# A change to a kernel

A Trainium2 kernel in raw Bass for eight cores. Each change is traced through the code before it is run; then its result is given, and at the end why.

## The inputs

From the reference program:

~~~python
D_MODEL = 1024
BATCH = 8
SEQ = 4096
DEPTH = 1
HEAD_DIM = 64
GRID_W = 64
NA_HEADS = 8
NA_WIN_ROWS = 8
NA_WIN_COLS = 16
NA_QBLOCK_COLS = 16
NA_KBLOCK_COLS = 32
DIL_GROUPS = ((128, 1), (512, 4), (2048, 16))
DIL_HEADS_PER_GROUP = 4
DIL_HEADS = DIL_HEADS_PER_GROUP * len(DIL_GROUPS)
NA_WIDTH = NA_HEADS * HEAD_DIM
DIL_WIDTH = DIL_HEADS * HEAD_DIM
DIL_OUT_WIDTH = DIL_HEADS_PER_GROUP * HEAD_DIM
IN_WIDTHS = (NA_WIDTH, NA_WIDTH, NA_WIDTH, DIL_WIDTH, DIL_WIDTH, DIL_WIDTH, D_MODEL, D_MODEL)
IN_WIDTH = sum(IN_WIDTHS)
D_FF = 4 * D_MODEL
PLE_DIM = 256
ROPE_THETA = 10000.0
RMS_EPS = 1e-6
NEG_INF = -1e30
def setup_inputs(seed: int = 0) -> dict:
    key = jax.random.key(seed)
    ks = jax.random.split(key, 20)
    f32 = jnp.float32
    def nrm(k, shape, fan_in):
        return jax.random.normal(k, shape, f32) * (fan_in ** -0.5)
    def gain(k, shape):
        return 1.0 + 0.01 * jax.random.normal(k, shape, f32)
    return {
        "x": jax.random.normal(ks[0], (BATCH, SEQ, D_MODEL), f32),
        "p": jax.random.normal(ks[1], (DEPTH, BATCH, SEQ, PLE_DIM), f32),
        "positions": (jnp.arange(SEQ, dtype=jnp.int32)[None, :]
                      + jax.random.randint(ks[2], (BATCH, 1), 0, 1024, dtype=jnp.int32)),
        "g_mix": gain(ks[3], (DEPTH, D_MODEL)),
        "w_in": nrm(ks[4], (DEPTH, D_MODEL, IN_WIDTH), D_MODEL),
        "rpb": 0.02 * jax.random.normal(ks[5], (DEPTH, NA_HEADS, 2 * NA_WIN_ROWS - 1, 2 * NA_WIN_COLS - 1), f32),
        "w_branch_na": nrm(ks[6], (DEPTH, NA_WIDTH, D_MODEL), NA_WIDTH),
        "w_branch_dil": nrm(ks[7], (DEPTH, DIL_OUT_WIDTH, D_MODEL), DIL_OUT_WIDTH),
        "w_out": nrm(ks[8], (DEPTH, D_MODEL, D_MODEL), D_MODEL),
        "g_mlp": gain(ks[9], (DEPTH, D_MODEL)),
        "w_up": nrm(ks[10], (DEPTH, D_MODEL, D_FF), D_MODEL),
        "w_down": nrm(ks[11], (DEPTH, D_FF, D_MODEL), D_FF),
        "g_ple": gain(ks[12], (DEPTH, D_MODEL)),
        "w_ple_gate": nrm(ks[13], (DEPTH, D_MODEL, D_MODEL), D_MODEL),
        "w_ple_proj": nrm(ks[14], (DEPTH, PLE_DIM, D_MODEL), PLE_DIM),
        "g_final": gain(ks[15], (D_MODEL,)),
    }
~~~

## The kernel

This version passes the check below. Parts that the changes do not touch are left out, as marked.

~~~python
import numpy as np
import ml_dtypes
from contextlib import ExitStack
import concourse.bass as bass
import concourse.mybir as mybir
from concourse.bass_utils import run_bass_kernel_spmd
F32 = mybir.dt.float32
BF16 = mybir.dt.bfloat16
I32 = mybir.dt.int32
ALU = mybir.AluOpType
AF = mybir.ActivationFunctionType
SEQ = 4096
# ... lines 13 to 15 left out
PI_SAFE = 3.1415925
TWO_PI = 6.283185307179586
CW1 = 6.28125
CW2 = TWO_PI - CW1
DILS = (1, 4, 16)
DIL_ORDER = (2, 1, 0)
NA_TAB = 736
N_NA = 32
# ... lines 24 to 30 stand in the diff
ENGINES = ("pe", "act", "dve", "pool", "sp")
class Sem:
    def __init__(self, handle, at):
        self.handle, self.n, self.at = handle, 0, at
    def up(self, *keys, by=1):
        self.n += by
        for k in keys:
            self.at[k] = (self.handle, self.n)
        return self.handle
class Waiter:
    def __init__(self, e, at):
        self.e, self.at, self.seen = e, at, {}
    def wait_ge(self, *key):
        if key not in self.at:
            return
        sem, n = self.at[key]
        if self.seen.get(sem.num, 0) < n:
            self.e.wait_ge(sem, n)
            self.seen[sem.num] = n
class Ring:
    def __init__(self, name, count, at):
        self.name, self.count, self.at, self.n, self.last = name, count, at, 0, {}
    def take(self, w, *value):
        i = self.n % self.count
        self.n += 1
        if i in self.last:
            w.wait_ge("free", self.name, *self.last[i])
        self.last[i] = value
        self.at["held", self.name, value] = i
        return i
    def held(self, *value):
        return self.at.get(("held", self.name, value), 0)
def _blk(w):
    K, N = w.shape
    return np.ascontiguousarray(w.reshape(K // 128, 128, N // 128, 128).transpose(2, 1, 0, 3))
def _prep_shared(inp):
    f32 = np.float32
    w_in = np.asarray(inp["w_in"][0], f32)
    sh = {}
    wD = np.empty((6, 128, 8, 384), f32)
    for P in range(2):
        for k, g in enumerate(DIL_ORDER):
            h0 = 4 * g + 2 * P
            lo, hi = np.arange(32), 32 + np.arange(32)
            half = [np.concatenate([base + 64 * h + part for base in (1536, 2304) for h in (h0, h0 + 1)]) for part in (lo, hi)]
            cols = np.concatenate(half + [3072 + 64 * h0 + np.arange(128)])
            wD[3 * P + k] = w_in[:, cols].reshape(8, 128, 384).transpose(1, 0, 2)
    sh["wD"] = wD.reshape(6, 128, 8 * 384)
    wN = np.empty((4, 128, 8, 256), f32)
    for pi in range(4):
        cols = np.concatenate([128 * pi + np.arange(128), 512 + 128 * pi + np.arange(128)])
        wN[pi] = w_in[:, cols].reshape(8, 128, 256).transpose(1, 0, 2)
    sh["wN"] = wN.reshape(4, 128, 8 * 256)
    sh["wNV"] = np.ascontiguousarray(w_in[:, 1024:1536].reshape(8, 128, 512).transpose(1, 0, 2).reshape(128, 4096))
# ... lines 85 to 89 left out
    def rows(w, s, hf):
# ... lines 91 to 108 left out
    tab = np.empty((8, 128, 4, NA_TAB), f32)
    for i in range(4):
        kc = (8 + 16 * i + np.arange(16)) % 64 if i < 3 else np.concatenate([np.arange(8), np.arange(56, 64)])
        qc = 16 * i + np.arange(32) if i < 3 else np.concatenate([np.arange(16), np.arange(48, 64)])
        cs = np.clip(qc - 8, 0, 48)[None, :]
# ... lines 114 to 127 left out
    half = 32
    invf = (f32(10000.0) ** (-(np.arange(half, dtype=f32)) / f32(half))).astype(f32)
    cst = np.zeros((128, 4), f32)
# ... lines 131 to 173 left out
def unit(dc):
    u = dc // 8
    return u, u // 3, DIL_ORDER[u % 3], dc % 8
def spread(ap, d, n):
    if d == 1:
        return ap[:, 512 * n:512 * n + 512]
    if d == 4:
        return ap.rearrange("p (j r) -> p r j", r=4)[:, n // 2, 512 * (n % 2):512 * (n % 2) + 512]
    return ap.rearrange("p (j r) -> p r j", r=16)[:, 2 * n:2 * n + 2, :]
def build_program(at):
    nc = bass.Bass("TRN2", target_bir_lowering=False)
    def din(name, shape, dt):
        return nc.dram_tensor(name, list(shape), dt, kind="ExternalInput").ap()
    x_d = din("x", [SEQ, D], F32)
    p_d = din("p", [SEQ, 256], F32)
    pos_d = din("pos", [1, SEQ], I32)
    cst_d = din("cst", [128, 4], F32)
    identb_d = din("ident_bf", [128, 128], BF16)
    dmask_d = din("dmask", [128, 1024], BF16)
    wD_d = din("wD", [6, 128, 3072], F32)
    wN_d = din("wN", [4, 128, 2048], F32)
    wNV_d = din("wNV", [128, 4096], F32)
    wS_d = din("wS", [N_LOADS, 128, 4096], F32)
    wA_d = din("wA", [128, 4096], F32)
    wB_d = din("wB", [128, 2048], F32)
    wPP_d = din("wPP", [128, 2048], F32)
    grows_d = din("grows", [4, D], F32)
    rpbx_d = din("rpbx", [8, 128, 4 * NA_TAB], F32)
    out_d = nc.dram_tensor("out", [SEQ, D], F32, kind="ExternalOutput").ap()
    wSb_d = nc.dram_tensor("wSb", [N_LOADS, 128, 4096], BF16).ap()
# ... lines 204 to 210 stand in the diff
        def sb(stack, name, shape, dt):
            return stack.enter_context(nc.sbuf_tensor("s_" + name, list(shape), dt))
        def sem(name):
            return Sem(es.enter_context(nc.semaphore(name)), at)
        banks = [es.enter_context(nc.psum_tensor(f"bank{i}", [128, 512], F32)) for i in range(8)]
        ptr_b = banks[7][:, :].bitcast(BF16)
        identb = sb(es, "identb", [128, 128], BF16)
        cst = sb(es, "cst", [128, 4], F32)
        dmask = sb(es, "dmask", [128, 1024], BF16)
        mhalf = sb(es, "mhalf", [128, 1], F32)
        with ExitStack() as mix:
            aT = sb(mix, "aT", [128, 8, SEQ], BF16)
# ... lines 223 to 225 left out
            with ExitStack() as phn:
# ... lines 227 to 238 left out
                pad = sb(phn, "bias_pad", [128, 2 * 4 * NA_TAB], F32)
                wqk = [sb(phn, f"wqk{i}", [128, 8, 256], BF16) for i in range(2)]
# ... lines 241 to 263 stand in the diff
        wA = sb(es, "wA", [128, 4, 1024], BF16)
        wB = sb(es, "wB", [128, 2, 1024], BF16)
# ... lines 266 to 281 left out
        const_in = sem("const_in")
        pos_in = sem("pos_in")
        x_in = [sem(f"x_in{i}") for i in range(3)]
        wqk_in = [sem(f"wqk_in{i}") for i in range(2)]
        wv_in = sem("wv_in")
        bias_in = [sem(f"bias_in{i}") for i in range(2)]
# ... lines 288 to 297 stand in the diff
        aT_out = sem("aT_out")
        aTg_in = sem("aTg_in")
        yg_in = sem("yg_in")
        pb_in = sem("pb_in")
        h_in = [sem(f"h_in{i}") for i in range(2)]
        grow_in = sem("grow_in")
        out_done = sem("out_done")
        pe_done = sem("pe_done")
        act_done = sem("act_done")
        dve_done = sem("dve_done")
        pool_done = sem("pool_done")
# ... lines 309 to 318 left out
        osr = [Ring(f"os{i}", 2, at) for i in range(2)]
        rcr = Ring("recip", 2, at)
# ... lines 321 to 328 stand in the diff
        ps = Ring("ps", 7, at)
        psT = Ring("psT", 1, at)
# ... lines 331 to 335 left out
        def sp_program():
# ... lines 337 to 342 left out
            def load_norm_x(t):
                if t < NT:
                    i = xr.take(w, t)
                    e.dma_start(out=xb[i][:], in_=x_d[t * 128:(t + 1) * 128, :]).then_inc(x_in[i].up(("x", t), by=16), 16)
            def keep_aT(f):
                for j in range(4):
                    w.wait_ge("aT", 4 * f + j)
# ... lines 350 to 368 stand in the diff
                        w.wait_ge("biased", 32 * (p - 2) + 31, hi)
                if p == 1:
                    for j in range(2):
                        w.wait_ge("an", NT - 1 - j)
                        w.wait_ge("square", NT - 1 - j)
                        w.wait_ge("free", "an", NT - 1 - j)
                for hi in range(2):
                    e.dma_start(out=bias[p % 2][:, hi], in_=rpbx_d[2 * p + hi].rearrange("p (i c) -> p i c", i=4)).then_inc(
                        bias_in[p % 2].up(("bias", p), by=16), 16)
# ... lines 378 to 387 left out
            def keep_y(*value):
                if value[0] == "na":
                    ft, n = divmod(value[1], 8)
                else:
                    _, P, _, n = unit(value[1])
# ... lines 393 to 396 left out
                e.dma_start(out=y_d[n][:, ft, :], in_=yst[i][:]).then_inc(yst_out[i].up(("free", "yst") + value, by=16), 16)
            def load_cs(dc):
                if dc < N_DIL:
# ... lines 400 to 460 stand in the diff
                w.wait_ge("end", 3, en)
            w.wait_ge("aT_kept", NG - 1)
# ... lines 463 to 465 left out
            e.dma_start(out=grow[:], in_=grows_d[1:4, :].partition_broadcast(128)).then_inc(grow_in.up(("grow",), by=16), 16)
# ... lines 467 to 505 left out
        def pool_program():
            e = nc.gpsimd
            w = Waiter(e, at)
            e.memset(mhalf[:], -0.5).then_inc(pool_done.up(("mhalf",)), 1)
# ... lines 510 to 517 stand in the diff
                if t < NT:
                    w.wait_ge("square", t)
                    e.tensor_scalar(out=ss[:, t:t + 1], in0=ss[:, t:t + 1], scalar1=1e-6, scalar2=None, op0=ALU.add).then_inc(
# ... lines 521 to 525 left out
            def scale_y(value, src):
# ... lines 527 to 529 left out
                for hi in range(2):
# ... lines 531 to 536 left out
                    e.tensor_tensor(out=yst[i][rows, :], in0=src[hi][rows, :], in1=recip[j][rows, :], op=ALU.mult).then_inc(
                        pool_done.up(*keys), 1)
                settle()
            def convert(l):
                e.dma_start(out=wSb_d[l], in_=wS_d[l]).then_inc(conv_in.up(("conv", l), by=16), 16)
            def load_wdl(u):
                if u < 6:
# ... lines 544 to 562 stand in the diff
                    for j in range(4):
                        w.wait_ge("aT", 4 * n + j)
                src = aT[:, :, n * 512:(n + 1) * 512].rearrange("p k (r c) -> p k r c", r=8)
                dst = aTb[abk.held(n)][:, :, i, :].rearrange("p k (r c) -> p k r c", r=8)
                if i < 3:
                    e.tensor_copy(out=dst, in_=src[:, :, :, 8 + 16 * i:24 + 16 * i]).then_inc(pool_done.up(("aTb", n, i)), 1)
                else:
                    e.tensor_copy(out=dst[:, :, :, 0:8], in_=src[:, :, :, 0:8]).then_inc(pool_done.up(), 1)
# ... lines 571 to 576 stand in the diff
                        norm_rstd(4 * (m + 1) + i + 2)
                    if m < 8:
# ... lines 579 to 587 left out
                    convert((m - 9) // 2)
# ... lines 589 to 606 stand in the diff
                if dc == N_DIL:
                    convert(23)
                if dc >= DLAG + 2 and unit(dc - DLAG - 2)[2] == 0:
                    _, _, _, n = unit(dc - DLAG - 2)
# ... lines 611 to 633 left out
                    e.tensor_tensor(out=mxT[:, c, :], in0=mm_[mmr.held("na", g, c)][:], in1=mm_[mmr.held("dl", g, c)][:], op=ALU.add).then_inc(
                        pool_done.up(("mxT", g, c), ("free", "mm", "na", g, c), ("free", "mm", "dl", g, c)), 1)
# ... lines 636 to 659 left out
        def pe_program():
# ... lines 661 to 717 left out
            def na_pv(s_):
# ... lines 719 to 728 left out
                for hi in range(2):
# ... lines 730 to 745 left out
                    if keys:
                        m.then_inc(pe_done.up(*keys), 1)
            def dproj(half, dc):
                u, P, g, n = unit(dc)
# ... lines 750 to 756 stand in the diff
                u, P, g, n = unit(dc)
                d = DILS[g]
                bps = SEQ // d // 128
                bk = banks[PJ + pj.take(w, "dV", dc)]
                w.wait_ge("wdl", u)
                for b4 in range(4):
                    nb = 4 * n + b4
                    sl = tsl(nb // bps + d * (nb % bps) * 128, 128, d)
# ... lines 765 to 791 stand in the diff
                u, P, g, n = unit(dc)
                first, width, pieces = dil_pieces(g, n, hs)
# ... lines 794 to 800 left out
                for hi in range(2):
                    bk = banks[OB + ob.held("dil", dc, hi)]
# ... lines 803 to 819 left out
            for m in range(N_NA + NLAG + 1):
                for i in range(4):
# ... lines 822 to 831 left out
                    if m < 7:
# ... lines 833 to 851 stand in the diff
            for en in ("act", "dve", "pool"):
# ... lines 853 to 857 left out
            def transposes(key, kind, g, tt):
                psT.take(w, key, g, tt)
                w.wait_ge("cn", kind, g, tt)
                src = cn[cnr.held(kind, g, tt)]
# ... lines 862 to 900 left out
            def up(g):
                for fc in range(32):
                    wu, l = slot("U", g, fc // 4, "p (o k j) -> p o k j", o=4, k=8)
                    bk = banks[ps.take(w, "up", g, fc)]
                    for tt in range(4):
                        w.wait_ge("cT", "c", g, tt)
                    for kc in range(8):
                        m = e.matmul(bk[:, :], lhsT=wu[:, fc % 4, kc, :], rhs=cT[:, kc, :], start=(kc == 0), stop=(kc == 7))
                    m.then_inc(pe_done.up(("up", g, fc), ("slot_read", l), ("up_end", g)), 1)
# ... lines 910 to 968 left out
        def act_program():
# ... lines 970 to 993 left out
            def na_exp(s_):
                c, i = divmod(s_, 4)
                first, width, pieces = na_pieces(c % 8)
                j = ptr.take(w, "na", s_)
                w.wait_ge("biased", s_, 0)
                w.wait_ge("biased", s_, 1)
                e.activation(out=PT[j][:, :, 0:width], in_=bz[bzr.held(s_)][:, :, 0:width], func=AF.Exp).then_inc(
# ... lines 1001 to 1008 stand in the diff
            def reciprocal(value, src, ready):
                i = rcr.take(w, *value)
                for hi in (1, 0):
                    w.wait_ge(*ready, hi)
                    e.activation(out=recip[i][64 * hi:64 * hi + 64, :], in_=src[hi][64 - 64 * hi:128 - 64 * hi, :], func=AF.Ln).then_inc(
# ... lines 1014 to 1031 stand in the diff
                if dc < 6:
                    w.wait_ge("vd_ones", dc)
                e.copy(out=vd[i][:, :, :].rearrange("p b (g j) -> p b g j", g=3)[:, :, 0:3:2, :],
                       in_=banks[PJ + pj.held("dV", dc)][:, :].rearrange("p (b h j) -> p b h j", b=4, h=2)).then_inc(
                    act_done.up(("vd", dc), ("free", "pj", "dV", dc)), 1)
            def dil_exp(x):
                dc, hs = divmod(x, 2)
                u, P, g, n = unit(dc)
                first, width, pieces = dil_pieces(g, n, hs)
# ... lines 1041 to 1061 left out
            for m in range(N_NA + NLAG + 1):
                for i in range(4):
# ... lines 1064 to 1072 left out
                    if m < 7:
                        if i % 2:
                            norm_out(4 * (m + 1) + i)
# ... lines 1076 to 1094 stand in the diff
                    if hs == 0 and 0 <= a - 1 < N_DIL and unit(a - 1)[2] == 0:
                        n = unit(a - 1)[3]
# ... lines 1097 to 1171 left out
        def dve_program():
# ... lines 1173 to 1195 left out
            def v_out_(n, i):
                w.wait_ge("projV", n, i)
                w.wait_ge("vst_ones", n % 2)
                w.wait_ge("V_kept", n - 2)
# ... lines 1200 to 1202 left out
            def na_bias(s_):
                c, i = divmod(s_, 4)
                p, n = divmod(c, 8)
# ... lines 1206 to 1213 stand in the diff
                                           in1=bias[p % 2][:, hi, i, first:first + width], op0=ALU.mult, op1=ALU.add).then_inc(
                        dve_done.up(("biased", s_, hi), ("free", "sc", "na", s_, hi)), 1)
            def na_out(c):
                i = osr[0].take(w, "na", c)
# ... lines 1218 to 1246 stand in the diff
                src = banks[PJ + pj.held("AB", dc, half)]
                w.wait_ge("dproj", dc, half)
                w.wait_ge("cs", dc)
                e.tensor_tensor(out=tt_[i][:, 0, :], in0=src[:, :], in1=cs[j][:, 0, :], op=ALU.mult).then_inc(dve_done.up(), 1)
                keys = [("t", dc, half), ("free", "pj", "AB", dc, half)]
# ... lines 1252 to 1254 left out
            def dil_mask(x):
                dc, hs = divmod(x, 2)
                u, P, g, n = unit(dc)
# ... lines 1258 to 1263 left out
            def add_acc(dc):
                u, P, g, n = unit(dc)
                for hi in range(2):
# ... lines 1267 to 1269 left out
                    e.tensor_tensor(out=a, in0=banks[OB + ob.held("dil", dc, hi)][:, :], in1=a, op=ALU.add).then_inc(
# ... lines 1271 to 1274 left out
                if t in (1, 3):
                    norm_out(t - 1)
# ... lines 1277 to 1286 stand in the diff
                        v_out_(m - 1, i)
                    if m < 7:
                        norm(4 * (m + 1) + i + 1)
                        if i % 2 == 0:
# ... lines 1291 to 1302 stand in the diff
                    a = dc - DLAG - 1
                    if hs == 1 and 0 <= a < N_DIL and unit(a)[2] != 2:
# ... lines 1305 to 1403 left out
    sh = _prep_shared(inputs)
    x = np.asarray(inputs["x"], np.float32)
    p = np.asarray(inputs["p"], np.float32)[0]
    pos = np.asarray(inputs["positions"], np.int32)
    if "nc" not in _CACHE:
        at = {}
# ... lines 1410 to 1421 left out
~~~

## The check

Each version is built for the chip and then run in the instruction-level simulator with its race detector on. The run must end, and the outputs must be finite and agree with the reference within bounds. A version can fail by a data race, a semaphore race, a deadlock, NaN or inf, wrong values, a read of memory that it has not written, or a refusal by the build. The simulator fills memory that was never written with NaN and refuses most reads of bytes that still belong to an earlier tile.

## Change 1, to the kernel above

~~~diff
--- before.py
+++ after.py
@@ -24,7 +24,8 @@
 N_DIL = 48
 LAG = 3
 NLAG = 3
-DLAG = 4
+DLAG = 10
+VLAG = 8
 N_LOADS = 24
 NSLOT = 7
 NG = 8
@@ -204,7 +205,7 @@
     aT_d = nc.dram_tensor("aT_keep", [NG, 128, 8, 512], BF16).ap()
     y_d = nc.dram_tensor("y_keep", [NG, 128, 6, 512], BF16).ap()
     v_d = nc.dram_tensor("v_keep", [4, NG, 128, 768], BF16).ap()
-    cs_d = nc.dram_tensor("cs_keep", [3, 2, 32, SEQ], F32).ap()
+    cs_d = nc.dram_tensor("cs_keep", [2, 32, SEQ], F32).ap()
     order = slot_order()
     slot_no = {(p, g, i): l for l, (p, g, i, _) in enumerate(order)}
     with ExitStack() as es:
@@ -241,23 +242,23 @@
                 qT = [sb(phn, f"qT{i}", [128, 512], BF16) for i in range(4)]
                 kT = [sb(phn, f"kT{i}", [128, 4, 128], BF16) for i in range(5)]
                 vv = [sb(phn, f"vv{i}", [128, 4, 192], BF16) for i in range(4)]
-                with ExitStack() as phz:
-                    bz = [sb(phz, f"bz{i}", [128, 2, 480], F32) for i in range(2)]
-                    osb = [[sb(phz, f"osb{hi}_{i}", [128, 512], F32) for i in range(2)] for hi in range(2)]
-                with ExitStack() as pht:
-                    posi = sb(pht, "posi", [128, 512], I32)
-                    ang = sb(pht, "ang", [128, 512], F32)
-                    kf = sb(pht, "kf", [128, 512], F32)
-                    ki = sb(pht, "ki", [128, 512], I32)
-                    rc = sb(pht, "rc", [128, 512], F32)
-                    cst_out = [sb(pht, f"cso{i}", [128, 512], F32) for i in range(2)]
+                bz = [sb(phn, f"bz{i}", [128, 2, 480], F32) for i in range(2)]
+                osb = [[sb(phn, f"osb{hi}_{i}", [128, 512], F32) for i in range(2)] for hi in range(2)]
+            with ExitStack() as pht:
+                skip = sb(pht, "skip_bias0", [128, 2 * 4 * NA_TAB], F32)
+                posi = sb(pht, "posi", [128, 512], I32)
+                ang = [sb(pht, f"ang{i}", [128, 512], F32) for i in range(2)]
+                rc = [sb(pht, f"rc{i}", [128, 512], F32) for i in range(2)]
+                kf = sb(pht, "kf", [128, 512], F32)
+                ki = sb(pht, "ki", [128, 512], I32)
+                cst_out = [sb(pht, f"cso{i}", [128, 512], F32) for i in range(4)]
             with ExitStack() as phd:
                 wdl = [sb(phd, f"wdl{i}", [128, 8, 384], BF16) for i in range(2)]
                 cs = [sb(phd, f"cs{i}", [128, 2, 512], F32) for i in range(2)]
-                AB = [sb(phd, f"AB{i}", [128, 2, 512], BF16) for i in range(2)]
                 tt_ = [sb(phd, f"t{i}", [128, 2, 512], F32) for i in range(4)]
-                qd = [sb(phd, f"qd{i}", [128, 512], BF16) for i in range(6)]
-                kd = [sb(phd, f"kd{i}", [128, 512], BF16) for i in range(6)]
+                AB = sb(phd, "AB", [128, 2, SEQ], BF16)
+                qd = [sb(phd, f"qd{i}", [128, SEQ], BF16) for i in range(2)]
+                kd = [sb(phd, f"kd{i}", [128, SEQ], BF16) for i in range(2)]
                 vd = [sb(phd, f"vd{i}", [128, 4, 192], BF16) for i in range(6)]
                 acc = [sb(phd, f"acc{i}", [128, SEQ], F32) for i in range(2)]
         bias = [bias0, bias1]
@@ -288,10 +289,10 @@
         v_out = [sem(f"v_out{i}") for i in range(2)]
         vv_in = [sem(f"vv_in{i}") for i in range(4)]
         yst_out = [sem(f"yst_out{i}") for i in range(2)]
-        cso_out = [sem(f"cso_out{i}") for i in range(2)]
+        cso_out = sem("cso_out")
         wdl_in = [sem(f"wdl_in{i}") for i in range(2)]
         cs_in = [sem(f"cs_in{i}") for i in range(2)]
-        qkd_in = [sem(f"qkd_in{i}") for i in range(6)]
+        qkd_in = [sem(f"qkd_in{i}") for i in range(2)]
         wpost_in = [sem(f"wpost_in{i}") for i in range(3)]
         slot_in = [sem(f"slot_in{i}") for i in range(NSLOT)]
         conv_in = sem("conv_in")
@@ -321,8 +322,6 @@
         ysr = Ring("yst", 2, at)
         csr = Ring("cs", 2, at)
         tr_ = Ring("t", 4, at)
-        abr = Ring("AB", 2, at)
-        qkr = Ring("qkd", 6, at)
         vdr = Ring("vd", 6, at)
         abk = Ring("aTb", 2, at)
         SC, OB, PJ = 0, 3, 6
@@ -350,19 +349,18 @@
                 e.dma_start(out=aT_d[f], in_=aT[:, :, f * 512:(f + 1) * 512]).then_inc(aT_out.up(("aT_kept", f), by=16), 16)
             def load_pos(half):
                 w.wait_ge("pos_read", half - 1)
+                w.wait_ge("V_kept", 7)
+                w.wait_ge("projV", 7, 3)
                 for k in range(4):
                     e.dma_start(out=posi[32 * k:32 * k + 32, :],
                                 in_=pos_d[0:1, 1024 * k + 512 * half:1024 * k + 512 * half + 512].partition_broadcast(32)).then_inc(
                         pos_in.up(("pos", half), by=16), 16)
-            def keep_cs(half, k):
-                gi, tab = k // 2, k % 2
-                d = DILS[gi]
-                i = (6 * half + k) % 2
-                w.wait_ge("cso", half, k)
-                dst = cs_d[gi, tab].rearrange("f (r q h j) -> q h f r j", r=d, q=4, h=2)
+            def keep_cs(half, tab):
+                w.wait_ge("cso", half, tab)
+                dst = cs_d[tab].rearrange("f (q h j) -> q h f j", q=4, h=2)
                 for q in range(4):
-                    e.dma_start(out=dst[q, half], in_=cst_out[i][32 * q:32 * q + 32, :].rearrange("f (r j) -> f r j", r=d)).then_inc(
-                        cso_out[i].up(("cso_kept", half, k), by=16), 16)
+                    e.dma_start(out=dst[q, half], in_=cst_out[2 * half + tab][32 * q:32 * q + 32, :]).then_inc(
+                        cso_out.up(("cs_kept",), by=16), 16)
             def load_bias(p):
                 if p >= 2:
                     for hi in range(2):
@@ -400,61 +398,68 @@
                     _, _, g, n = unit(dc)
                     i = csr.take(w, dc)
                     w.wait_ge("biased", 32 * 2 + 31, 1)
-                    w.wait_ge("cso_kept", 1, 5)
-                    w.wait_ge("cso_kept", 1, 4)
+                    w.wait_ge("cs_kept")
                     for r in range(4):
-                        e.dma_start(out=cs[i][32 * r:32 * r + 32, :, :], in_=cs_d[g, :, :, 512 * n:512 * n + 512].rearrange("a f t -> f a t")).then_inc(
+                        e.dma_start(out=cs[i][32 * r:32 * r + 32, :, :], in_=cs_d[:, :, 512 * n:512 * n + 512].rearrange("a f t -> f a t")).then_inc(
                             cs_in[i].up(("cs", dc), by=16), 16)
-            def arrange(dc):
-                i = qkr.take(w, dc)
-                j = abr.held(dc)
+            def arrange(u, cols, key):
+                w.wait_ge("na_end")
+                w.wait_ge("biased", 4 * N_NA - 1, 1)
+                w.wait_ge("recip", "na", N_NA - 1)
+                w.wait_ge("att_end", u - 2)
+                for half in range(2):
+                    for hi in range(2):
+                        for k, dst in enumerate((qd[u % 2], kd[u % 2])):
+                            e.dma_start(out=dst[64 * hi + 32 * half:64 * hi + 32 * half + 32, cols],
+                                        in_=AB[64 * k + 32 * hi:64 * k + 32 * hi + 32, half, cols]).then_inc(
+                                qkd_in[u % 2].up(key, ("arranged", u), by=16), 16)
+            def arrange_after(dc):
+                u, P, g, n = unit(dc)
                 w.wait_ge("rot", dc, 0)
                 w.wait_ge("rot", dc, 1)
-                for half in range(2):
-                    for hi in range(2):
-                        for k, dst in enumerate((qd, kd)):
-                            e.dma_start(out=dst[i][64 * hi + 32 * half:64 * hi + 32 * half + 32, :],
-                                        in_=AB[j][64 * k + 32 * hi:64 * k + 32 * hi + 32, half, :]).then_inc(
-                                qkd_in[i].up(("qkd", dc), ("free", "AB", dc), by=16), 16)
+                if g == 0:
+                    arrange(u, slice(512 * n, 512 * n + 512), ("qkd", dc))
+                elif n == 7:
+                    arrange(u, slice(0, SEQ), ("qkd", dc))
             for t in range(3):
                 load_norm_x(t)
-            load_pos(0)
-            load_bias(0)
-            load_norm_x(3)
-            load_norm_x(4)
-            load_norm_x(5)
-            load_norm_x(6)
+            for t in range(3, 7):
+                load_norm_x(t)
             for m in range(N_NA + NLAG + 1):
                 if 2 <= m <= N_NA + 1:
                     load_v(m - 2)
                 if m < 7:
                     for j in range(4):
                         load_norm_x(4 * (m + 1) + j + 3)
-                    if m == 0:
-                        keep_aT(0)
-                    keep_aT(m + 1)
                 if m == 0:
-                    load_pos(1)
-                if m in (1, 2):
-                    for k in range(6):
-                        keep_cs(m - 1, k)
+                    load_bias(0)
                 if 1 <= m < 9:
                     keep_v(m - 1)
                 if m == 8:
                     load_bias(1)
+                if 8 <= m < 16:
+                    keep_aT(m - 8)
+                if m in (9, 11):
+                    load_pos((m - 9) // 2)
+                if m == 16:
+                    for half in range(2):
+                        for tab in range(2):
+                            keep_cs(half, tab)
                 if m in (12, 20):
                     load_bias(m // 8 + 1)
                 if m >= NLAG + 2:
                     keep_y("na", m - NLAG - 2)
-                if m >= 30:
-                    load_cs(m - 30)
+                if m in (N_NA - 2, N_NA - 1):
+                    load_cs(m - N_NA + 2)
                 if m >= N_NA:
-                    arrange(m - N_NA)
+                    load_cs(m - N_NA + 2)
             keep_y("na", N_NA - 1)
-            for dc in range(DLAG, N_DIL + DLAG + 2):
+            for dc in range(NLAG + 1):
+                arrange_after(dc)
+            for dc in range(NLAG + 1, N_DIL + DLAG + 2):
                 load_cs(dc + 2)
                 if dc < N_DIL:
-                    arrange(dc)
+                    arrange_after(dc)
                 if dc >= DLAG + 2 and unit(dc - DLAG - 2)[2] == 0:
                     keep_y("dil", dc - DLAG - 2)
             for en in ("pe", "act", "dve", "pool"):
@@ -510,8 +515,6 @@
             e.dma_start(out=wqk[0][:], in_=wN_d[0].rearrange("p (k n) -> p k n", k=8)).then_inc(wqk_in[0].up(("wqk", 0), by=16), 16)
             e.dma_start(out=wv[:], in_=wNV_d.rearrange("p (k n) -> p k n", k=8)).then_inc(wv_in.up(("wv",), by=16), 16)
             e.dma_start(out=wqk[1][:], in_=wN_d[1].rearrange("p (k n) -> p k n", k=8)).then_inc(wqk_in[1].up(("wqk", 1), by=16), 16)
-            for i in range(2):
-                e.memset(vst[i][:], 1.0).then_inc(pool_done.up(("vst_ones", i)), 1)
             def settle():
                 e.wait_ge(pool_done.handle, pool_done.n)
             def norm_rstd(t):
@@ -544,19 +547,29 @@
                     if u < 2:
                         w.wait_ge("biased", 32 * 2 + 31, 0)
                         w.wait_ge("biased", 32 * 2 + 31, 1)
-                    w.wait_ge("dproj_end", u - 2)
+                    if u >= 2:
+                        w.wait_ge("dprojV", 8 * u - 9)
                     e.dma_start(out=wdl[u % 2][:], in_=wD_d[u].rearrange("p (k n) -> p k n", k=8)).then_inc(
                         wdl_in[u % 2].up(("wdl", u), by=16), 16)
             def rotate(dc):
-                i = abr.take(w, dc)
+                u, P, g, n = unit(dc)
+                d = DILS[g]
+                if n == 0:
+                    w.wait_ge("arranged", u - 1)
                 for half in range(2):
                     w.wait_ge("t", dc, 0)
                     w.wait_ge("t", dc, 1)
                     keys = [("rot", dc, half)]
                     if half:
                         keys += [("free", "t", dc, 0), ("free", "t", dc, 1)]
-                    e.tensor_tensor(out=AB[i][:, half, :], in0=tt_[tr_.held(dc, half)][:, 0, :], in1=tt_[tr_.held(dc, 1 - half)][:, 1, :],
-                                    op=ALU.add if half else ALU.subtract).then_inc(pool_done.up(*keys), 1)
+                    a, b = tt_[tr_.held(dc, half)][:, 0, :], tt_[tr_.held(dc, 1 - half)][:, 1, :]
+                    o = AB[:, half, :]
+                    if d == 1:
+                        o = o[:, 512 * n:512 * n + 512]
+                    else:
+                        o = o.rearrange("p (r j) -> p r j", r=d)[:, :, 512 // d * n:512 // d * (n + 1)]
+                        a, b = a.rearrange("p (j r) -> p r j", r=d), b.rearrange("p (j r) -> p r j", r=d)
+                    e.tensor_tensor(out=o, in0=a, in1=b, op=ALU.add if half else ALU.subtract).then_inc(pool_done.up(*keys), 1)
             def block_tokens(n, i):
                 if i == 0:
                     abk.take(w, n)
@@ -571,6 +584,8 @@
                     e.tensor_copy(out=dst[:, :, :, 8:16], in_=src[:, :, :, 56:64]).then_inc(pool_done.up(("aTb", n, i)), 1)
             for t in range(6):
                 norm_rstd(t)
+            for i in range(2):
+                e.memset(vst[i][:], 1.0).then_inc(pool_done.up(("vst_ones", i)), 1)
             for m in range(N_NA + NLAG + 1):
                 for i in range(4):
                     if m < 7:
@@ -589,18 +604,16 @@
                 if m == 29:
                     load_wdl(0)
                     load_wdl(1)
-                if m == N_NA - 1:
-                    for i in range(4):
-                        e.memset(vd[i][:], 1.0).then_inc(pool_done.up(("vd_ones", i)), 1)
                 if m >= N_NA:
                     rotate(m - N_NA)
             w.wait_ge("biased", 4 * N_NA - 1, 1)
-            for i in (4, 5):
+            w.wait_ge("na_end")
+            for i in range(6):
                 e.memset(vd[i][:], 1.0).then_inc(pool_done.up(("vd_ones", i)), 1)
-            for dc in range(DLAG, N_DIL + DLAG + 2):
+            for dc in range(NLAG + 1, N_DIL + DLAG + 2):
                 if dc < N_DIL:
                     rotate(dc)
-                    if dc % 8 == 1:
+                    if dc % 8 == 7:
                         load_wdl(dc // 8 + 1)
                     if dc % 4 == 3:
                         convert(11 + dc // 4)
@@ -750,7 +763,7 @@
                 bk = banks[PJ + pj.take(w, "AB", dc, half)]
                 w.wait_ge("wdl", u)
                 for kc in range(8):
-                    m = e.matmul(bk[:, :], lhsT=wdl[u % 2][:, kc, 128 * half:128 * half + 128], rhs=spread(aT[:, kc, :], DILS[g], n),
+                    m = e.matmul(bk[:, :], lhsT=wdl[u % 2][:, kc, 128 * half:128 * half + 128], rhs=aT[:, kc, 512 * n:512 * n + 512],
                                  start=(kc == 0), stop=(kc == 7))
                 m.then_inc(pe_done.up(("dproj", dc, half)), 1)
             def dproj_v(dc):
@@ -765,27 +778,26 @@
                     for kc in range(8):
                         m = e.matmul(bk[:, b4 * 128:(b4 + 1) * 128], lhsT=aT[:, kc, sl], rhs=wdl[u % 2][:, kc, 256:384],
                                      start=(kc == 0), stop=(kc == 7))
-                m.then_inc(pe_done.up(("dprojV", dc), ("dproj_end", u)), 1)
+                m.then_inc(pe_done.up(("dprojV", dc)), 1)
             def dil_scores(x):
                 dc, hs = divmod(x, 2)
                 u, P, g, n = unit(dc)
                 first, width, pieces = dil_pieces(g, n, hs)
                 bk = [banks[SC + sc.take(w, "dil", x, hi)] for hi in range(2)]
-                w.wait_ge("qkd", dc)
-                for kb in sorted({kb // 4 for _, kb, _, _ in pieces}):
-                    w.wait_ge("qkd", 8 * u + kb)
+                if g == 0:
+                    for k in range(max(n - 1, 0), min(n + 2, 8)):
+                        w.wait_ge("qkd", 8 * u + k)
+                else:
+                    w.wait_ge("qkd", 8 * u + 7)
                 for (c0, kb, q0, nq) in pieces:
                     for hi in range(2):
                         rows = slice(64 * hi, 64 * hi + 64)
-                        m = e.matmul(bk[hi][:, c0:c0 + nq], lhsT=kd[qkr.held(8 * u + kb // 4)][rows, 128 * (kb % 4):128 * (kb % 4) + 128],
-                                     rhs=qd[qkr.held(dc)][rows, q0:q0 + nq], start=True, stop=True, skip_group_check=True)
+                        m = e.matmul(bk[hi][:, c0:c0 + nq], lhsT=kd[u % 2][rows, 128 * kb:128 * kb + 128],
+                                     rhs=qd[u % 2][rows, 512 * n + q0:512 * n + q0 + nq], start=True, stop=True, skip_group_check=True)
                         if (c0, kb) == pieces[-1][0:2]:
                             keys = [("dil_score", x, hi)]
-                            if hs and hi:
-                                if n > 0:
-                                    keys.append(("free", "qkd", dc - 1))
-                                if n == 7:
-                                    keys.append(("free", "qkd", dc))
+                            if hs and hi and n == 7:
+                                keys.append(("att_end", u))
                             m.then_inc(pe_done.up(*keys), 1)
             def dil_pv(x):
                 dc, hs = divmod(x, 2)
@@ -833,19 +845,17 @@
                         transpose_norm(4 * (m + 1) + i)
                     if m >= N_NA and i < 2:
                         dproj(i, m - N_NA)
-                    if m >= N_NA and i == 2:
-                        dproj_v(m - N_NA)
                     if 0 <= s_ - LAG < 4 * N_NA:
                         na_pv(s_ - LAG)
-            for dc in range(DLAG, N_DIL + DLAG + 1):
+            for dc in range(NLAG + 1, N_DIL + DLAG + 1):
                 for hs in range(2):
                     x = 2 * (dc - DLAG) + hs
-                    if x < 2 * N_DIL:
+                    if 0 <= x < 2 * N_DIL:
                         dil_scores(x)
                     if dc < N_DIL:
                         dproj(hs, dc)
-                        if hs:
-                            dproj_v(dc)
+                    if hs and 0 <= dc - VLAG < N_DIL:
+                        dproj_v(dc - VLAG)
                     if 0 <= x - 2 < 2 * N_DIL:
                         dil_pv(x - 2)
             ended(3, "pe", pe_done)
@@ -1001,8 +1011,6 @@
                     act_done.up(("na_exp", s_), ("free", "bz", s_)), 1)
             def na_out(c):
                 i = osr[1].take(w, "na", c)
-                w.wait_ge("cso_kept", 1, 4)
-                w.wait_ge("cso_kept", 1, 5)
                 w.wait_ge("na_out", c, 1)
                 e.copy(out=osb[1][i][:], in_=banks[OB + ob.held("na", c, 1)][:, :]).then_inc(
                     act_done.up(("osb", c, 1), ("free", "ob", "na", c, 1)), 1)
@@ -1014,18 +1022,13 @@
                         act_done.up(("lnsum", *value, hi)), 1)
                 w.wait_ge("lnsum", *value, 0)
                 e.activation(out=recip[i][:], in_=recip[i][:], func=AF.Exp, scale=-1.0).then_inc(act_done.up(("recip",) + value), 1)
-            def tables(half):
-                for k in range(6):
-                    gi, tab = k // 2, k % 2
-                    n_ = 6 * half + k
+            def tables():
+                for half in range(2):
                     w.wait_ge("angs", half)
                     w.wait_ge("rcs", half)
-                    if n_ >= 2:
-                        w.wait_ge("cso_kept", (n_ - 2) // 6, (n_ - 2) % 6)
-                    src = (rc, ang)[tab]
-                    e.activation(out=cst_out[n_ % 2][:].rearrange("p (r j) -> p r j", r=DILS[gi]),
-                                 in_=src[:].rearrange("p (j r) -> p r j", r=DILS[gi]), func=AF.Sin).then_inc(
-                        act_done.up(("cso", half, k)), 1)
+                    for tab in range(2):
+                        e.activation(out=cst_out[2 * half + tab][:], in_=(rc, ang)[tab][half][:], func=AF.Sin).then_inc(
+                            act_done.up(("cso", half, tab)), 1)
             def dv_out(dc):
                 i = vdr.take(w, dc)
                 w.wait_ge("dprojV", dc)
@@ -1076,19 +1079,17 @@
                         norm_square(4 * (m + 1) + i + 2)
                     if 8 <= m < N_NA and i == 3:
                         q_out(m)
-                    if m >= N_NA and i == 2:
-                        dv_out(m - N_NA)
                     if i == 3 and m >= NLAG + 1:
                         reciprocal(("na", m - NLAG - 1), [osb[hi][osr[hi].held("na", m - NLAG - 1)] for hi in range(2)], ("osb", m - NLAG - 1))
-                if m in (1, 2):
-                    tables(m - 1)
-            for dc in range(DLAG, N_DIL + DLAG + 2):
+                if m == 15:
+                    tables()
+            for dc in range(NLAG + 1, N_DIL + DLAG + 2):
                 for hs in range(2):
                     x = 2 * (dc - DLAG) + hs
-                    if x < 2 * N_DIL:
+                    if 0 <= x < 2 * N_DIL:
                         dil_exp(x)
-                    if hs == 1 and dc < N_DIL:
-                        dv_out(dc)
+                    if hs == 1 and 0 <= dc - VLAG < N_DIL:
+                        dv_out(dc - VLAG)
                     a = dc - DLAG - 1
                     if hs == 1 and 0 <= a < N_DIL and unit(a)[2] == 2:
                         first_acc(a)
@@ -1206,8 +1207,6 @@
                 first, width, pieces = na_pieces(n)
                 j = bzr.take(w, s_)
                 w.wait_ge("bias", p)
-                w.wait_ge("cso_kept", 1, 4)
-                w.wait_ge("cso_kept", 1, 5)
                 for hi in range(2):
                     w.wait_ge("na_score", s_, hi)
                     e.scalar_tensor_tensor(out=bz[j][:, hi, 0:width], in0=banks[SC + sc.held("na", s_, hi)][:, 0:width], scalar=0.125,
@@ -1218,29 +1217,42 @@
                 w.wait_ge("na_out", c, 0)
                 e.tensor_copy(out=osb[0][i][:], in_=banks[OB + ob.held("na", c, 0)][:, :]).then_inc(
                     dve_done.up(("osb", c, 0), ("free", "ob", "na", c, 0)), 1)
-            def angles(half):
-                w.wait_ge("pos", half)
-                w.wait_ge("cso", half - 1, 5)
-                e.tensor_copy(out=ang[:], in_=posi[:]).then_inc(dve_done.up(("ang0", half), ("pos_read", half)), 1)
-                w.wait_ge("ang0", half)
-                e.tensor_scalar(out=ang[:], in0=ang[:], scalar1=cst[:, 0:1], scalar2=None, op0=ALU.mult).then_inc(dve_done.up(("ang1", half)), 1)
-                w.wait_ge("ang1", half)
-                e.tensor_scalar(out=ki[:], in0=ang[:], scalar1=float(1.0 / TWO_PI), scalar2=None, op0=ALU.mult).then_inc(dve_done.up(("ki", half)), 1)
-                w.wait_ge("ki", half)
-                e.tensor_copy(out=kf[:], in_=ki[:]).then_inc(dve_done.up(("kf", half)), 1)
-                w.wait_ge("kf", half)
-                e.scalar_tensor_tensor(out=ang[:], in0=kf[:], scalar=-CW1, in1=ang[:], op0=ALU.mult, op1=ALU.add).then_inc(dve_done.up(("ang2", half)), 1)
-                w.wait_ge("ang2", half)
-                e.scalar_tensor_tensor(out=ang[:], in0=kf[:], scalar=-CW2, in1=ang[:], op0=ALU.mult, op1=ALU.add).then_inc(dve_done.up(("ang3", half)), 1)
-                w.wait_ge("ang3", half)
-                e.tensor_scalar(out=rc[:], in0=ang[:], scalar1=float(np.pi / 2), scalar2=None, op0=ALU.add).then_inc(dve_done.up(("rc0", half)), 1)
-                w.wait_ge("rc0", half)
-                e.tensor_scalar(out=kf[:], in0=rc[:], scalar1=float(np.pi), scalar2=-TWO_PI, op0=ALU.is_gt, op1=ALU.mult).then_inc(dve_done.up(("kf2", half)), 1)
-                w.wait_ge("kf2", half)
-                e.tensor_tensor(out=rc[:], in0=rc[:], in1=kf[:], op=ALU.add).then_inc(dve_done.up(("rc1", half)), 1)
-                w.wait_ge("rc1", half)
-                e.tensor_scalar(out=rc[:], in0=rc[:], scalar1=PI_SAFE, scalar2=-PI_SAFE, op0=ALU.min, op1=ALU.max).then_inc(dve_done.up(("rcs", half)), 1)
-                e.tensor_scalar(out=ang[:], in0=ang[:], scalar1=PI_SAFE, scalar2=-PI_SAFE, op0=ALU.min, op1=ALU.max).then_inc(dve_done.up(("angs", half)), 1)
+            def angles(half, step):
+                a, r = ang[half], rc[half]
+                if step == 0:
+                    w.wait_ge("pos", half)
+                    w.wait_ge("V_kept", 7)
+                    w.wait_ge("projV", 7, 3)
+                    e.tensor_copy(out=a[:], in_=posi[:]).then_inc(dve_done.up(("ang0", half), ("pos_read", half)), 1)
+                if step == 1:
+                    w.wait_ge("ang0", half)
+                    e.tensor_scalar(out=a[:], in0=a[:], scalar1=cst[:, 0:1], scalar2=None, op0=ALU.mult).then_inc(dve_done.up(("ang1", half)), 1)
+                if step == 2:
+                    w.wait_ge("ang1", half)
+                    e.tensor_scalar(out=ki[:], in0=a[:], scalar1=float(1.0 / TWO_PI), scalar2=None, op0=ALU.mult).then_inc(dve_done.up(("ki", half)), 1)
+                if step == 3:
+                    w.wait_ge("ki", half)
+                    e.tensor_copy(out=kf[:], in_=ki[:]).then_inc(dve_done.up(("kf", half)), 1)
+                if step == 4:
+                    w.wait_ge("kf", half)
+                    e.scalar_tensor_tensor(out=a[:], in0=kf[:], scalar=-CW1, in1=a[:], op0=ALU.mult, op1=ALU.add).then_inc(dve_done.up(("ang2", half)), 1)
+                if step == 5:
+                    w.wait_ge("ang2", half)
+                    e.scalar_tensor_tensor(out=a[:], in0=kf[:], scalar=-CW2, in1=a[:], op0=ALU.mult, op1=ALU.add).then_inc(dve_done.up(("ang3", half)), 1)
+                if step == 6:
+                    w.wait_ge("ang3", half)
+                    e.tensor_scalar(out=r[:], in0=a[:], scalar1=float(np.pi / 2), scalar2=None, op0=ALU.add).then_inc(dve_done.up(("rc0", half)), 1)
+                if step == 7:
+                    w.wait_ge("rc0", half)
+                    e.tensor_scalar(out=kf[:], in0=r[:], scalar1=float(np.pi), scalar2=-TWO_PI, op0=ALU.is_gt, op1=ALU.mult).then_inc(dve_done.up(("kf2", half)), 1)
+                if step == 8:
+                    w.wait_ge("kf2", half)
+                    e.tensor_tensor(out=r[:], in0=r[:], in1=kf[:], op=ALU.add).then_inc(dve_done.up(("rc1", half)), 1)
+                if step == 9:
+                    w.wait_ge("rc1", half)
+                    e.tensor_scalar(out=r[:], in0=r[:], scalar1=PI_SAFE, scalar2=-PI_SAFE, op0=ALU.min, op1=ALU.max).then_inc(dve_done.up(("rcs", half)), 1)
+                if step == 10:
+                    e.tensor_scalar(out=a[:], in0=a[:], scalar1=PI_SAFE, scalar2=-PI_SAFE, op0=ALU.min, op1=ALU.max).then_inc(dve_done.up(("angs", half)), 1)
             def rotary(dc, half):
                 i = tr_.take(w, dc, half)
                 j = csr.held(dc)
@@ -1277,10 +1289,12 @@
             for m in range(N_NA + NLAG + 1):
                 for i in range(4):
                     s_ = 4 * (m - NLAG) + i
+                    if i == 3 and m >= NLAG + 1:
+                        na_out(m - NLAG - 1)
                     if 0 <= s_ < 4 * N_NA:
                         na_bias(s_)
-                    if i == 3 and m >= NLAG + 1:
-                        na_out(m - NLAG - 1)
+                    if 10 <= m < 16:
+                        angles((m - 10) // 3, 4 * ((m - 10) % 3) + i)
                     if m < N_NA and i == (0 if m < 8 else 1):
                         k_out(m)
                     if 1 <= m < 9 and i % 2:
@@ -1291,12 +1305,10 @@
                             norm_out(4 * (m + 1) + i)
                     if m >= N_NA and i < 2:
                         rotary(m - N_NA, i)
-                if m in (0, 1):
-                    angles(m)
-            for dc in range(DLAG, N_DIL + DLAG + 1):
+            for dc in range(NLAG + 1, N_DIL + DLAG + 1):
                 for hs in range(2):
                     x = 2 * (dc - DLAG) + hs
-                    if x < 2 * N_DIL:
+                    if 0 <= x < 2 * N_DIL:
                         dil_mask(x)
                     if dc < N_DIL:
                         rotary(dc, hs)
~~~

### Trace

1. Hunks in order.
- Constants: `DLAG` 4 to 10, new `VLAG = 8`.
- `cs_d` loses its dilation axis.
- SBUF: `bz`/`osb` move into `phn`. `pht` becomes a sibling scope behind `skip_bias0`. `AB` is one [128,2,4096], and `qd`/`kd` are two full-length tiles each.
- Semaphores: one `cso_out`, two `qkd_in`. Rings `AB` and `qkd` go.
- SP: `load_pos`, `keep_cs`, `load_cs`, `arrange` and `arrange_after` change; bias, aT, pos and table traffic is rescheduled.
- Pool: `vst` memset is later, `load_wdl` has a new wait and trigger, `rotate` permutes, the `vd` memset is later, the loop starts at 4.
- PE: natural-order `dproj`, lagged `dproj_v`, scores from whole-unit `qd`/`kd`.
- ACT: `tables` once, lagged `dv_out`.
- DVE: `angles` in eleven steps, `cso_kept` waits dropped, `na_out` before `na_bias`.

2. Space. `phd` is now wdl 12 KiB, cs 8, tt_ 16, AB 16, qd+kd 32, vd 9, acc 32, or 125 KiB; `aT` adds 64. The remaining `mix` tiles (lines 223 to 225) are left out, so the total cannot be formed. The step stays open without a finding.

3. Tables. Do `ang`, `rc` and `kf` survive interleaving? Half 0 runs steps 0 to 11 at m=10..12, and half 1 at m=13..15. Step 11 matches no branch. `ang` and `rc` are per half. `kf` of half 1 is written at step 3, after half 0's step 9 waited for `rc1`, whose producer was the last reader of `kf`. `posi` is reloaded behind `("pos_read", 0)`. ACT calls `tables()` after m=15, matching `angs` and `rcs`. SP stores at m=16 and every `load_cs` waits for the total `("cs_kept",)`: 16 DMAs, value 256. That total cannot be reached early. Closed.

4. `rotate` shapes. For d=16, n=1, `o` is `AB` viewed as [p,16,256] sliced 32:64, and `a` is 512 natural tokens viewed as [p,16,32]. Token 512n+16j+r lands at 256r+32n+j, the residue-major order that `qd[..., 512*n+q0]` expects. `cs` is in natural order too, as is `rhs=aT[:, kc, 512*n:512*n+512]`. For d=1 the slices are plain. All operands are SBUF, as Pool requires. Closed.

5. `AB` reuse. Unit 1's first `rotate` (dc 8) waits for `("arranged", 0)`, the full 8 DMAs issued at dc=7. `qd[u%2]` is overwritten only after `("att_end", u-2)`, put on PE's last score matmul. For u=2 that is PE step 17, which needs `qkd` of unit 0, so no cycle appears. Closed.

6. V lag. Does the ring of six `vd` hold? At step dc, `dproj_v(dc-8)` runs while `dil_pv(x-2)` works on dc-11. The slot needed is that of dc-14, whose pv is three steps behind in program order. The last V is dc=47 at step 55, and the loop reaches 58. `vd_ones` for all six is written by Pool before its loop over dc, ahead of ACT's `dv_out(0)` at step 8. No stall.

7. `load_wdl` timing. Which loads are issued? m=29 gives `load_wdl(0)` and `load_wdl(1)`. The loop is now `for dc in range(NLAG + 1, ...)`, from 4, with `if dc % 8 == 7: load_wdl(dc // 8 + 1)`. By hand: dc=7 calls `load_wdl(1)`; dc=15 calls 2; 23 calls 3; 31 calls 4; 39 calls 5; 47 calls 6, refused by `u < 6`. The old condition `dc % 8 == 1` started with dc=9 and u=2, so unit 1 was loaded once. Unit 1 is now loaded twice.

8. Is the second load of `wdl[1]` ordered after the first? For u=1 the waits are `biased` 95 for both heads, already seen by Pool, and `if u >= 2` skips the `dprojV` wait. No wait on `wdl_in[1]` stands before the DMA. Could completion reach Pool indirectly? Rotations 0 to 7 follow `t`, which follows `dproj(…, 0..7)`, and those wait for `("wdl", 0)`, on `wdl_in[0]`. `dproj_v` for those units reads `wdl[0]` as well. The first PE wait on unit 1 is at dc=8, and its recorded value is that of the second load, 32. Thus no printed line observes the first DMA's completion before the second is issued. The Trainium skill's DMA page says two DMAs on the same engine or queue are not ordered, and that only a completion semaphore orders them. Two DMAs therefore write all 128x8x384 elements of `wdl[1]` with nothing between: an unordered write after write. The bytes are identical and PE waits for both, so values stay right; the access pair is still unordered.

9. Does any reader of `wdl[1]` get in between? `dproj(0, 8)` waits for 32, both loads landed. No further read hazard there. Loads 2 to 5 wait for `("dprojV", 8u-9)`, issued by PE at step 8u-1 before `dproj(0, 8u)`; PE completes matmuls in order, and the last dproj of unit u-2 is earlier still. Closed.

10. `qkd_in`. Units 2 and 5 (g=0) arrange per chunk: 8 DMAs, +128 each, on one semaphore. For u=2 on `qkd_in[0]`, unit 0 leaves 128; chunk 0 ends at 256, chunk 1 at 384, chunk 7 at 1152. PE waits for `("qkd", 16)` and `("qkd", 17)`, i.e. 256 and 384, while `arrange_after(18)` waits only for `rot` and `att_end`. Is chunk 1 issued after chunk 0 has landed? No wait says so. The skill warns that two in-flight DMAs sharing one semaphore can let increments of the later one fill the earlier count. So a wait for a chunk may be met by later chunks with that one incomplete. This is a second fault: an ambiguous wait, and behind it a possible stale read of `qd`/`kd`.

11. Do units with g of 4 or 16 share that fault? They issue one batch at n=7 and wait for its total. Unit 2's base is settled, since `att_end` 0 follows the wait for 128. Only units 2 and 5 can be exposed.

12. `na_end` is set in lines not printed (the pv keys), so the aliasing of `qd`, `kd` and `vd` with the NA tiles is not judged. The SP reorder of bias, aT and pos loads adds no backward wait: `load_bias(0)` at m=0 precedes its use at m=3 on DVE.

13. Weighing. Two faults stand. The double load of `wdl[1]` at dc=7 exists on every schedule, since no wait orders the pair, and comes first in the run. The shared `qkd_in` counts follow later. The forecast is a data race on `wdl[1]`, with a semaphore race on `qkd_in` as the alternative if same-queue DMA writes were taken as ordered.

Verdict before the run: it fails with a data race (chance of passing: 6 in 100).

### Result

The version failed with a data race.

~~~text
RaceCondition: Single-core race (core 0)
WRITE(s_wdl1) without proper synchronization with prior op WRITE(s_wdl1) that updates wdl_in1 to 16, but this WRITE only waited on wdl_in1 >= 0. Both are SDMA packets (numbered per (queue, engine) ring, over the whole run, in the order their producers registered them): prior is packets on SWDGE queue 0 (qPoolDynamic) engines 0,1,2,3,4,5,6,7,8,9,10,11,12,13,14,15 (#17 on engine 0); current is packets on SWDGE queue 0 (qPoolDynamic) engines 0,1,2,3,4,5,6,7,8,9,10,11,12,13,14,15 (#19 on engine 0): same ring (engine 0), but no packet from #17 up to (not including) #19 carries DMB or WB, and a bit  [cut]
Prior Instruction I-1753 :  PL DMACopy out=[dt.bfloat16@s_wdl1_set:[[3072, 128], [1, 3072]]] in=[dt.float32@wD_set+393216:[[3072, 128], [1, 3072]]] queue=qPoolDynamic mode=Copy oob_is_err=True cce_op=AluOpType.bypass single_packet=False ant_dge_precooked=False  update:S[wdl_in1]+=16
Current Instruction I-1830 :  PL DMACopy out=[dt.bfloat16@s_wdl1_set:[[3072, 128], [1, 3072]]] in=[dt.float32@wD_set+393216:[[3072, 128], [1, 3072]]] queue=qPoolDynamic mode=Copy oob_is_err=True cce_op=AluOpType.bypass single_packet=False ant_dge_precooked=False  update:S[wdl_in1]+=16
~~~

## Trying a fix

Steps 7 and 8: I-1753 (#17) is the `load_wdl(1)` of m=29, and I-1830 (#19) is the one of dc=7, waiting only on `wdl_in1 >= 0`. The duplicate must go. Step 10's shared `qkd_in` slip is mended too: each chunk must wait for its predecessor.

~~~diff
--- before.py
+++ after.py
@@ -419,4 +419,6 @@
                 w.wait_ge("rot", dc, 1)
                 if g == 0:
+                    if n:
+                        w.wait_ge("qkd", dc - 1)
                     arrange(u, slice(512 * n, 512 * n + 512), ("qkd", dc))
                 elif n == 7:
@@ -614,5 +616,5 @@
                 if dc < N_DIL:
                     rotate(dc)
-                    if dc % 8 == 7:
+                    if dc % 8 == 7 and dc > 7:
                         load_wdl(dc // 8 + 1)
                     if dc % 4 == 3:
~~~

Each unit's weights are now loaded once, and loads 2 to 5 keep their `dprojV` wait. In units 2 and 5 the increments of chunk n come after SP has seen those of chunk n-1, so PE's waits at 256, 384 and on are exact. SP waits only for DMAs already issued, so no cycle forms. No tile or semaphore is added. The main risk is a hidden aliasing fault between `phd` and the NA tiles in the left-out lines. Chance of passing: 77 in 100.

The patched version passed the check.

The pass shows that the check finds no fault with both edits in place. It does not show that none hid behind the `wdl[1]` pair, because the `if n:` wait mends a second one that step 10 predicted. `dc > 7` alone cures that pair, while the `if n:` wait was never run apart, and nothing was run on a chip. "each chunk must wait for its predecessor" is too strong: chunk 0 is exempt, and a semaphore per chunk would also do. The patch gives up having two `arrange` chunks in flight. The aliasing risk was a guess at left-out lines.

## Why change 1 failed

The deciding rule is on the Trainium skill's DMA page: a shared queue or engine does not order two DMAs' writes, and the order a kernel author has is a wait on the completion semaphore.

The earlier kernel used `dc % 8 == 1`, first met at dc=9 with u=2, so unit 1 was loaded once and needed no such wait.

On a chip, both copies carry the same bytes and PE's recorded count for unit 1 is 32, reached only when both have landed. By the code this pair therefore spoils no value, and only the checker objects (not run).

The trace in hindsight. The verdict was right, by the true cause: step 7 found the second load, step 8 that nothing orders it.

Step 10 is false in "waits only for `rot` and `att_end`": `arrange` also waits for `na_end`, `biased` and `recip`. None of these waits on an earlier chunk. An increment that a wait did not count is safe when ordered after the wait or after the increments that the wait counted, and here the next chunk's is ordered after neither. Step 11 misnames its units: 4 and 16 are dilations, and their g is 1 and 2; its finding holds for them.

The first run settles steps 7 and 8, not step 10. In the patched version each chunk of units 2 and 5 after the first waits for the one before it, so its pass does not show what the check would say of those chunks without the wait.

Steps 2 and 12 stopped at left-out lines.

To carry over. When a loop's start or a prefetch trigger moves, list every index it now loads, including those preloaded before the loop. For each repeat, drop it if it is not needed, or check that a wait on the first DMA's semaphore precedes the second, either on the issuing engine or on another engine whose later signal the issuing engine waits for.
